# A change to a kernel

A Trainium2 kernel in Tile for eight cores. Each change is traced through the code before it is run; then its result is given, and at the end why.

## The inputs

From the reference program:

~~~python
D_MODEL = 1024
BATCH = 1
SEQ = 256
DEPTH = 4
N_MIXERS = 3
HEAD_DIM = 64
RMS_EPS = 1e-6
NSA_HEADS = 16
NSA_GROUPS = 4
NSA_REP = NSA_HEADS // NSA_GROUPS
NSA_KV = NSA_GROUPS * HEAD_DIM
CMP_BLOCK = 32
CMP_STRIDE = 16
CMP_HIDDEN = 256
SLC_BLOCK = 64
SLC_TOPK = 16
WINDOW = 512
WIN_QBLOCK = 128
NSA_Q_CHUNK = 64
NSA_IN = NSA_HEADS * HEAD_DIM + 6 * NSA_KV + 3 * NSA_HEADS
NSA_SPLITS = [NSA_HEADS * HEAD_DIM + i * NSA_KV for i in range(7)]
MOBA_HEADS = 16
MOBA_BLOCK = 256
MOBA_TOPK = 3
MOBA_Q_CHUNK = 32
CONV_WIDTH = 3
D_FF = -(-8 * D_MODEL // (3 * 256)) * 256
kernel_name = "hybrid_nsa_moba_shortconv_trunk"
_drawn_inputs = setup_float32
def setup_float32(seed: int = 0) -> dict:
    key = jax.random.key(0)
    ks = jax.random.split(key, 20)
    f32 = jnp.float32
    n_a = (DEPTH + 2) // 3
    n_b = (DEPTH + 1) // 3
    n_c = DEPTH // 3
    def w(k, shape, fan_in):
        return jax.random.normal(k, shape, f32) * (fan_in ** -0.5)
    def gain(k, shape):
        return 1.0 + 0.02 * jax.random.normal(k, shape, f32)
    return {
        "x": jax.random.normal(ks[0], (BATCH, SEQ, D_MODEL), f32),
        "norm_mix": gain(ks[1], (DEPTH, D_MODEL)),
        "norm_ffn": gain(ks[2], (DEPTH, D_MODEL)),
        "norm_final": gain(ks[3], (D_MODEL,)),
        "ffn_w_gate": w(ks[4], (DEPTH, D_MODEL, D_FF), D_MODEL),
        "ffn_w_up": w(ks[5], (DEPTH, D_MODEL, D_FF), D_MODEL),
        "ffn_w_down": w(ks[6], (DEPTH, D_FF, D_MODEL), D_FF),
        "nsa_w_in": w(ks[7], (n_a, D_MODEL, NSA_IN), D_MODEL),
        "nsa_w_out": w(ks[8], (n_a, NSA_HEADS * HEAD_DIM, D_MODEL), NSA_HEADS * HEAD_DIM),
        "nsa_cmp_pos_k": 0.1 * jax.random.normal(ks[9], (n_a, CMP_BLOCK, HEAD_DIM), f32),
        "nsa_cmp_pos_v": 0.1 * jax.random.normal(ks[10], (n_a, CMP_BLOCK, HEAD_DIM), f32),
        "nsa_cmp_k_w1": w(ks[11], (n_a, CMP_BLOCK * HEAD_DIM, CMP_HIDDEN), CMP_BLOCK * HEAD_DIM),
        "nsa_cmp_k_w2": w(ks[12], (n_a, CMP_HIDDEN, HEAD_DIM), CMP_HIDDEN),
        "nsa_cmp_v_w1": w(ks[13], (n_a, CMP_BLOCK * HEAD_DIM, CMP_HIDDEN), CMP_BLOCK * HEAD_DIM),
        "nsa_cmp_v_w2": w(ks[14], (n_a, CMP_HIDDEN, HEAD_DIM), CMP_HIDDEN),
        "moba_w_in": w(ks[15], (n_b, D_MODEL, 3 * MOBA_HEADS * HEAD_DIM), D_MODEL),
        "moba_w_out": w(ks[16], (n_b, MOBA_HEADS * HEAD_DIM, D_MODEL), MOBA_HEADS * HEAD_DIM),
        "conv_w_in": w(ks[17], (n_c, D_MODEL, 3 * D_MODEL), D_MODEL),
        "conv_w": w(ks[18], (n_c, CONV_WIDTH, D_MODEL), CONV_WIDTH),
        "conv_w_out": w(ks[19], (n_c, D_MODEL, D_MODEL), D_MODEL),
    }
def setup_float32(seed=0):
    import zlib
    import numpy as np
    out = dict(_drawn_inputs(seed))
    spreads = {}
    factors = {'norm_final': 3.001, 'nsa_cmp_pos_k': 6.399}
    for name, (base, spread) in spreads.items():
        noise = np.random.default_rng([zlib.crc32(name.encode()), seed]).standard_normal(out[name].shape)
        drawn = base * np.exp(spread * noise) if base else spread * noise
        out[name] = __import__('jax').numpy.asarray(drawn.astype(out[name].dtype))
    for name, factor in factors.items():
        out[name] = (out[name] * factor).astype(out[name].dtype)
    return out
def setup_inputs():
    return {k: jnp.asarray(v).astype(jnp.bfloat16) for k, v in setup_float32(0).items()}
~~~

## The kernel

This version passes the check below. Parts that the changes do not touch are left out, as marked.

~~~python
from concourse import mybir
import concourse.bass as bass
BF = mybir.dt.bfloat16
F32 = mybir.dt.float32
AF = mybir.ActivationFunctionType
OP = mybir.AluOpType
AX = mybir.AxisListType
ALL = ("core_a", "core_b", "hbm")
P = 128
NEG = -1e30
EPS = 1e-6
G8 = [list(range(8))]
FT = (128, 128, 96)
GC = 0.7978845608028654
def input_shard_spec():
    return {
# ... lines 17 to 21 left out
        "conv_w_out": (None, None, ALL),
        "conv_w": (None, None, ALL),
        "nsa_cmp_pos_k": (None, "hbm", None),
        "nsa_cmp_pos_v": (None, "hbm", None),
        "nsa_cmp_k_w1": (None, "hbm", None),
        "nsa_cmp_v_w1": (None, "hbm", None),
    }
def bc(ap, shape):
    return ap.to_broadcast(shape)
class Kernel:
    def __init__(self, tc, ins, outs, pools):
        self.tc, self.nc, self.ins, self.outs = tc, tc.nc, ins, outs
        self.wp, self.cp, self.wk, self.ps = pools
# ... lines 35 to 47 stand in the diff
        self.idb = cp.tile([P, P], BF, name="idb")
        self.mask = cp.tile([P, P], BF, name="mask")
        self.maskc = cp.tile([P, 2, 16], BF, name="maskc")
        self.valid = cp.tile([P, 2], F32, name="valid")
        self.ones = cp.tile([P, 1], BF, name="ones")
        self.onesf = cp.tile([P, P], F32, name="onesf")
        nc.vector.memset(self.onesf[:], 1.0)
        self.mhalf = cp.tile([P, 1], F32, name="mhalf")
        nc.vector.memset(self.mhalf[:], -0.5)
        nc.vector.memset(self.ones[:], 1.0 / 1024)
        nc.gpsimd.memset(self.idf[:], 0.0)
        nc.gpsimd.affine_select(out=self.idf[:], in_=self.idf[:], compare_op=OP.not_equal, fill=1.0,
                                base=0, pattern=[[-1, P]], channel_multiplier=1)
        nc.vector.tensor_copy(self.idb[:], self.idf[:])
        nc.gpsimd.memset(self.mask[:], 0.0)
        nc.gpsimd.affine_select(out=self.mask[:], in_=self.mask[:], compare_op=OP.is_ge, fill=NEG,
                                base=0, pattern=[[-1, P]], channel_multiplier=1)
        nc.gpsimd.memset(self.maskc[:], 0.0)
        nc.gpsimd.affine_select(out=self.maskc[:], in_=self.maskc[:], compare_op=OP.is_ge, fill=NEG,
                                base=-31, pattern=[[128, 2], [-16, 16]], channel_multiplier=1)
        nc.gpsimd.memset(self.valid[:], 0.5)
# ... lines 69 to 93 stand in the diff
        w = {}
        goff = (pid // 2) * 64
        for n, i in (("kc", 0), ("vc", 1)):
            w[n] = wp.tile([P, 8, 64], BF, name=f"nsa{n}{l}")
            self.load(w[n][:], src[:, :, bass.ds(goff + (1024 + 256 * i), 64)])
        w["q"] = wp.tile([P, 8, P], BF, name=f"nsaq{l}")
        self.load(w["q"][:], src[:, :, bass.ds(pid * P, P)])
        for n, i in (("ks", 2), ("kw", 4)):
            w[n] = wp.tile([P, 8, 64], BF, name=f"nsa{n}{l}")
            self.load(w[n][:], src[:, :, bass.ds(goff + (1024 + 256 * i), 64)])
        w["w1"] = []
        for i, n in enumerate(("nsa_cmp_k_w1", "nsa_cmp_v_w1")):
            t = wp.tile([P, 8, 256], BF, name=f"nsaw1{i}{l}")
            self.load(t[:], ins[n][l].rearrange("(j p) f -> p j f", p=P))
            w["w1"].append(t)
        w["vg"] = wp.tile([P, 8, 134], BF, name=f"nsavg{l}")
        for j, i in ((0, 3), (1, 5)):
            self.load(w["vg"][:, :, j * 64:(j + 1) * 64], src[:, :, bass.ds(goff + (1024 + 256 * i), 64)])
        for b in range(3):
            self.load(w["vg"][:, :, 128 + 2 * b:130 + 2 * b], src[:, :, bass.ds(pid * 2 + (2560 + 16 * b), 2)])
        w["w2"] = wp.tile([P, 2, 2, 64], BF, name=f"nsaw2{l}")
        for i, n in enumerate(("nsa_cmp_k_w2", "nsa_cmp_v_w2")):
            self.load(w["w2"][:, i], ins[n][l].rearrange("(m p) d -> p m d", p=P))
        w["o"] = wp.tile([P, 8, P], BF, name=f"nsao{l}")
        self.load(w["o"][:], ins["nsa_w_out"][l].rearrange("(r p) f -> p r f", p=P))
        return w
    def load_3(self, name, oname):
        wp, ins, pid = self.wp, self.ins, self.pid
        src = ins[name][0].rearrange("(r p) f -> p r f", p=P)
        w = {}
        for i in range(3):
            w[i] = wp.tile([P, 8, P], BF, name=f"{name}{i}")
            self.load(w[i][:], src[:, :, bass.ds(pid * P + 1024 * i, P)])
        w["o"] = wp.tile([P, 8, P], BF, name=oname)
        self.load(w["o"][:], ins[oname][0].rearrange("(r p) f -> p r f", p=P))
        return w
    def load_ffn(self, i):
        wp, ins = self.wp, self.ins
        w = {}
        for n in ("gate", "up"):
            src = ins["ffn_w_" + n][i].rearrange("(r p) f -> p r f", p=P)
            w[n] = []
            for h in range(2):
                t = wp.tile([P, 4, 352], BF, name=f"{n}{i}{h}")
                self.load(t[:], src[:, 4 * h:4 * h + 4, :])
                w[n].append(t)
        w["down"] = []
        for m, k in enumerate(FT):
            t = wp.tile([P, 1024], BF, name=f"down{i}{m}")
            self.load(t[:k, :], ins["ffn_w_down"][i, m * P:m * P + k, :])
            w["down"].append(t)
        return w
    def prep(self):
        nc, cp = self.nc, self.cp
        pv = self.ppt()
# ... lines 149 to 163 stand in the diff
        self.h = [cp.tile([P, P], F32, name=f"h{t}") for t in range(2)]
        for t in range(2):
            nc.vector.tensor_copy(self.h[t][:], po[:, t * P:(t + 1) * P])
    def first_norm(self, t):
        nc, cp, wk = self.nc, self.cp, self.wk
        sq = wk.tile([P, 1024], BF, name="sqx", tag="k2", bufs=3)
        ss = wk.tile([P, 1], F32, name="ssx", tag="ssx", bufs=2)
        nc.scalar.activation(sq[:], self.x[t][:], AF.Square, accum_out=ss[:])
        ms = wk.tile([P, 1], F32, name="msx", tag="msx", bufs=2)
        nc.vector.tensor_scalar(ms[:], ss[:], 1.0 / 1024, EPS, OP.mult, OP.add)
        rs = cp.tile([P, 1], F32, name=f"rs0{t}")
        nc.gpsimd.tensor_tensor(rs[:], ms[:], self.mhalf[:], OP.pow)
        at = self.atb[6 + t]
        for c in range(2):
            px = self.pbig()
            pxb = px[:].bitcast(BF)
            for r in range(4):
# ... lines 181 to 187 stand in the diff
        nc.vector.tensor_scalar(dg[:], self.idf[:], rs[:], None, OP.mult)
        pr = self.psm()
        nc.tensor.matmul(pr[:, 0:P], self.onesf[:], dg[:], start=True, stop=True)
        rb = wk.tile([P, P], F32, name="rb", tag="rb", bufs=4)
        nc.scalar.copy(rb[:], pr[:, 0:P])
        return rb
    def sem(self):
        s = self.cc.sems[self.nsem]
        self.nsem += 1
        return s
    def gather(self, dst, src, pat="R p f -> S p R f"):
        s = self.sem()
        inc = self.cc.remote_dma_broadcast_einops(dst, src, remote_sem=s, repeat=pat)
        self.cc.wait_inc(s, inc, acquire=[dst])
    def alltoall(self, dst, src):
# ... lines 203 to 222 stand in the diff
        nc.vector.tensor_reduce(ms[:], self.stb[k][:].rearrange("p r f -> p (r f)"), AX.X, OP.add)
        rs = wk.tile([P, 1], F32, name="rs", tag="rs", bufs=4)
        nc.gpsimd.tensor_tensor(rs[:], ms[:], self.mhalf[:], OP.pow)
        return rs
    def proj(self, out, w, at, n=P):
        for r in range(8):
# ... lines 229 to 255 stand in the diff
        scs = []
        for h in range(2):
            sc = self.pbig()
            d = slice(h * 64, h * 64 + 64)
            nc.tensor.matmul(sc[:, 0:nk], self.mqk[d, 0, hs], self.mqk[d, 1, 0:nk], start=True, stop=False)
            scs.append(sc)
        for h in range(2):
            nc.tensor.matmul(scs[h][:, nk - P:nk], self.idb[:], self.mask[:], start=False, stop=True)
        for h in range(2):
            nc.vector.tensor_reduce(nm[:, h:h + 1], scs[h][:, 0:nk], AX.X, OP.max)
        nc.vector.tensor_scalar(nm[:], nm[:], -0.125, None, OP.mult)
        for h in range(2):
            self.softmax_p(scs[h][:, 0:nk], pt[:, h, :], sm, h, nm[:, h:h + 1], 0.125)
        ri = wk.tile([P, 2], F32, name="ri", tag="ri", bufs=2)
# ... lines 270 to 300 stand in the diff
        nc.vector.tensor_tensor(self.z[:, o0:o0 + P], bcu[:, 1, :], bcu[:, 2, :], OP.mult)
        y = wk.tile([P, P], F32, name="y", tag="y", bufs=2)
        cw = self.gall
        nc.vector.tensor_scalar(y[:], self.z[:, o0 - 2:o0 - 2 + P], cw[:, 72:73], None, OP.mult)
# ... lines 305 to 312 stand in the diff
        s["qk"] = cp.tile([P, 3, 256], BF, name=f"qk{l}")
        s["v"] = cp.tile([P, 2, P], BF, name=f"v{l}")
        s["hid"] = cp.tile([P, 2, 2, 16], BF, name=f"hid{l}")
        s["kcT"] = cp.tile([P, 2, 16], BF, name=f"kcT{l}")
# ... lines 317 to 335 stand in the diff
            nc.vector.tensor_tensor(
                kb[d].rearrange("p i c j -> p i (c j)"),
                pcv[d].rearrange("p i (m a) -> p i m a", a=2)[:, :, :, par],
# ... lines 339 to 345 stand in the diff
            for m in range(2):
                for j in range(8):
# ... lines 348 to 363 stand in the diff
            nc.tensor.matmul(pv[:, 0:134], at[:, r, :], w["vg"][:, r, :], start=(r == 0), stop=(r == 7))
        nc.scalar.activation(s["v"][:, t, :], pv[:, 0:P], AF.Copy, scale=rs[:])
        rh = wk.tile([P, 1], F32, name="rh", tag="rh", bufs=2)
# ... lines 367 to 380 stand in the diff
        scs = []
        for h in range(2):
            sc = self.pbig()
            d = slice(h * 64, h * 64 + 64)
            scv = sc[:, 0:2 * nk].rearrange("p (x k) -> p x k", x=2)
            for x in range(2):
                nc.tensor.matmul(scv[:, x, :], s["qk"][d, 0, hs], s["qk"][d, 1 + x, 0:nk], start=True, stop=False)
                nc.tensor.matmul(scv[:, x, nk - P:nk], self.idb[:], self.mask[:], start=False, stop=True)
            scs.append(scv)
        nmv = nms[:, 2:6].rearrange("p (x h) -> p x h", h=2)
        for h in range(2):
            nc.vector.tensor_reduce(nmv[:, :, h], scs[h], AX.X, OP.max)
        nc.vector.tensor_scalar(nms[:, 2:6], nms[:, 2:6], -0.125, None, OP.mult)
        for h in range(2):
            for x in range(2):
                c = 2 + 2 * x + h
                self.softmax_p(scs[h][:, x, :], pts[x][:, h, :], sms, c, nms[:, c:c + 1], 0.125)
        pid = self.vpid
        base = (pid // 2) * 2
        n0, n1 = (0, 7) if t == 0 else (7, 15)
        n = n1 - n0
        pre = wk.tile([P, 4, 8], F32, name="pre", tag="pre", bufs=2)
        cr = [c[:].rearrange("p r (a c) -> p r a c", c=8) for c in self.crb[l]]
        if t == 0:
            nc.vector.tensor_tensor(pre[:, :, 0:7].unsqueeze(1), cr[0][:, bass.ds(base, 1), :, 0:7],
                                    cr[0][:, bass.ds(base + 1, 1), :, 1:8], OP.add)
        else:
            nc.vector.tensor_tensor(pre[:, :, 0:1].unsqueeze(1), cr[0][:, bass.ds(base, 1), :, 7:8],
                                    cr[1][:, bass.ds(base + 1, 1), :, 0:1], OP.add)
            nc.vector.tensor_tensor(pre[:, :, 1:8].unsqueeze(1), cr[1][:, bass.ds(base, 1), :, 0:7],
                                    cr[1][:, bass.ds(base + 1, 1), :, 1:8], OP.add)
        pr = pre[:, :, 0:n]
        gl = wk.tile([P, 4, 8], F32, name="gl", tag="gl", bufs=2)
        nc.vector.tensor_tensor(gl[:, :, 0:n], pr, pr, OP.mult)
        nc.vector.tensor_scalar(gl[:, :, 0:n], gl[:, :, 0:n], 0.044715, 1.0, OP.mult, OP.add)
# ... lines 416 to 432 stand in the diff
        nc.tensor.matmul(sc[:, 0:32], self.idb[:], bc(self.maskc[:, t, :].unsqueeze(1), [P, 2, 16]), start=False, stop=True)
        nc.vector.tensor_reduce(nms[:, 0:2], scv, AX.X, OP.max)
        nc.vector.tensor_scalar(nms[:, 0:2], nms[:, 0:2], -0.125, None, OP.mult)
        ptc = wk.tile([P, 2, 16], BF, name="ptc", tag="ptc", bufs=2)
        for h in range(2):
            self.softmax_p(scv[:, h, :], ptc[:, h, 0:ncmp], sms, h, nms[:, h:h + 1], 0.125)
        f = wk.tile([P, 6], F32, name="f", tag="f", bufs=2)
        nc.vector.reciprocal(f[:], sms[:])
        nc.vector.scalar_tensor_tensor(f[:], gt[:], 1.0, f[:], OP.add, OP.mult)
        for x in range(2):
            for h in range(2):
                c = 2 + 2 * x + h
# ... lines 445 to 500 stand in the diff
                m = c * 4 + q
                for k, K in enumerate(FT):
# ... lines 503 to 524 stand in the diff
        for r in range(8):
            nc.tensor.transpose(px[:, r * P:(r + 1) * P], self.atb[k % 8][:, r, :], self.idb[:])
# ... lines 527 to 534 stand in the diff
        self.orb = [cp.tile([P, 8, P], BF, name=f"orb{k}") for k in range(4)]
# ... lines 536 to 543 stand in the diff
        W["m2"] = self.load_3("conv_w_in", "conv_w_out")
# ... lines 545 to 589 stand in the diff
        tc.sbuf_pool(name="c", bufs=1) as cp,
        tc.sbuf_pool(name="k", bufs=2) as wk,
        tc.psum_pool(name="ps", bufs=1) as ps,
    ):
        Kernel(tc, ins, outs, (wp, cp, wk, ps)).run()
~~~

## The check

Each version is built for the chip and then run in the instruction-level simulator with its race detector on. The run must end, and the outputs must be finite and agree with the reference within bounds. A version can fail by a data race, a semaphore race, a deadlock, NaN or inf, wrong values, a read of memory that it has not written, or a refusal by the build. The simulator fills memory that was never written with NaN and refuses most reads of bytes that still belong to an earlier tile. Tile gives a tile its slot at its first write; tiles of one tag take their slots in the order in which the code first writes them, while other ready work may be reordered; a deadlock over slots is found when the kernel is built.

## Change 1, to the kernel above

~~~diff
--- before.py
+++ after.py
@@ -35,13 +35,13 @@
         self.nsem = 0
         self.xt = {}
     def pj(self):
-        return self.ps.tile([P, 512], F32, name="pj", tag="pj", bufs=2)
+        return self.ps.tile([P, 512], F32, name="pj", tag="pj", bufs=3)
     def pbig(self):
         return self.ps.tile([P, 512], F32, name="pb", tag="pb", bufs=3)
     def psm(self):
         return self.ps.tile([P, 512], F32, name="psm", tag="psm", bufs=2)
     def ppt(self):
-        return self.ps.tile([P, 1024], BF, name="ppt", tag="ppt", bufs=1)
+        return self.ps.tile([P, 1024], BF, name="pb", tag="pb", bufs=3)
     def consts(self):
         nc, cp = self.nc, self.cp
         self.idf = cp.tile([P, P], F32, name="idf")
@@ -69,25 +69,43 @@
         nc.gpsimd.affine_select(out=self.valid[:], in_=self.valid[:], compare_op=OP.is_ge, fill=0.0,
                                 base=-31, pattern=[[128, 2]], channel_multiplier=1)
     def load(self, out, in_):
+        n = 1
+        for d in out.shape:
+            n *= d
+        run = in_.shape[-1] * 2
+        us = n * 2 / (180e3 if run < 512 else 330e3)
+        self.queue.append((out, in_, us))
+    def load_now(self, out, in_):
         return self.nc.sync.dma_start(out=out, in_=in_)
+    def flush(self, us, after=None):
+        self.credit += us
+        while self.queue and self.credit > 0:
+            out, in_, t = self.queue.pop(0)
+            d = self.nc.sync.dma_start(out=out, in_=in_)
+            if after is not None:
+                self.tc.add_manual_dep(d.ins, after.ins.name, mybir.DependencyInfo(
+                    mybir.DependencyClass.Sync, mybir.DependencyReason.DATA), reason="behind the send")
+            self.credit -= t
+        if not self.queue:
+            self.credit = 0.0
     def load_first(self):
         nc, cp, ins = self.nc, self.cp, self.ins
         pid = self.pid = nc.sync.partition_id()
         self.x = [cp.tile([P, 1024], BF, name=f"x{t}") for t in range(2)]
         self.xo = cp.tile([P, 2, P], BF, name="xo")
-        for t in range(2):
-            self.load(self.x[t][:], ins["x"][0, t * P:(t + 1) * P, :])
-        self.load(self.xo[:], ins["x"][0].rearrange("(h p) d -> p h d", p=P)[:, :, bass.ds(pid * P, P)])
         self.vec = cp.tile([75, P], BF, name="vec")
-        self.load(self.vec[0:32, :], ins["norm_mix"].rearrange("i (r p) -> (i r) p", p=P))
-        self.load(self.vec[32:64, :], ins["norm_ffn"].rearrange("i (r p) -> (i r) p", p=P))
-        self.load(self.vec[64:72, :], ins["norm_final"].rearrange("(r p) -> r p", p=P))
-        self.load(self.vec[72:75, :], ins["conv_w"][0])
         self.posr = cp.tile([32, P], BF, name="posr")
-        for l in range(2):
-            for i, n in enumerate(("nsa_cmp_pos_k", "nsa_cmp_pos_v")):
-                self.load(self.posr[l * 16 + i * 8:l * 16 + i * 8 + 8, :],
-                          ins[n][l].rearrange("(j a) d -> j (a d)", a=2))
+        self.load_now(self.x[0][:], ins["x"][0, 0:P, :])
+        self.load_now(self.vec[0:32, :], ins["norm_mix"].rearrange("i (r p) -> (i r) p", p=P))
+        self.load_now(self.x[1][:], ins["x"][0, P:2 * P, :])
+        self.load_now(self.vec[32:64, :], ins["norm_ffn"].rearrange("i (r p) -> (i r) p", p=P))
+        self.load_now(self.vec[64:72, :], ins["norm_final"].rearrange("(r p) -> r p", p=P))
+        self.load_now(self.vec[72:75, :], ins["conv_w"][0])
+    def load_first2(self):
+        ins, pid = self.ins, self.pid
+        for i, n in enumerate(("nsa_cmp_pos_k", "nsa_cmp_pos_v")):
+            self.load_now(self.posr[i * 16:i * 16 + 16, :], ins[n].rearrange("l (j a) d -> (l j) (a d)", a=2))
+        self.load_now(self.xo[:], ins["x"][0].rearrange("(h p) d -> p h d", p=P)[:, :, bass.ds(pid * P, P)])
     def load_nsa(self, l):
         wp, ins, pid = self.wp, self.ins, self.pid
         src = ins["nsa_w_in"][l].rearrange("(r p) f -> p r f", p=P)
@@ -149,15 +167,16 @@
         nc.tensor.transpose(pv[:, 0:75], self.vec[:], self.idb[0:75, 0:75])
         self.gall = cp.tile([P, 75], F32, name="gall")
         nc.vector.tensor_copy(self.gall[:], pv[:, 0:75])
-        pid = nc.vector.partition_id()
-        self.vpid = pid
+        self.vpid = nc.vector.partition_id()
         self.gown = cp.tile([P, 9], F32, name="gown")
         nc.vector.tensor_copy(self.gown[:].unsqueeze(2),
-                              self.gall[:, 0:72].rearrange("p (i r) -> p i r", r=8)[:, :, bass.ds(pid, 1)])
+                              self.gall[:, 0:72].rearrange("p (i r) -> p i r", r=8)[:, :, bass.ds(self.vpid, 1)])
+    def prep2(self):
+        nc, cp = self.nc, self.cp
         pp = self.ppt()
         nc.tensor.transpose(pp[:, 0:32], self.posr[:], self.idb[0:32, 0:32])
         self.post = cp.tile([P, 2, 2, 8], F32, name="post")
-        nc.vector.tensor_copy(self.post[:].rearrange("p l i j -> p (l i j)"), pp[:, 0:32])
+        nc.vector.tensor_copy(self.post[:].rearrange("p i l j -> p (i l j)"), pp[:, 0:32])
         po = self.ppt()
         for t in range(2):
             nc.tensor.transpose(po[:, t * P:(t + 1) * P], self.xo[:, t, :], self.idb[:])
@@ -181,7 +200,7 @@
                 nc.tensor.transpose(pxb[:, r * P:(r + 1) * P], self.x[t][:, (4 * c + r) * P:(4 * c + r + 1) * P], self.idb[:])
             nc.vector.tensor_tensor(at[:, 4 * c:4 * c + 4, :], pxb[:, 0:512].rearrange("p (r f) -> p r f", r=4),
                                     bc(self.gall[:, 4 * c:4 * c + 4].unsqueeze(2), [P, 4, P]), OP.mult)
-        return at, rs, self.bcast_rs(rs)
+        return at, rs
     def bcast_rs(self, rs):
         nc, wk = self.nc, self.wk
         dg = wk.tile([P, P], F32, name="dg", tag="dg", bufs=2)
@@ -203,20 +222,22 @@
         s = self.sem()
         inc = self.cc.remote_dma_broadcast_einops(dst, src, remote_sem=s, rearrange="R p S f -> S p R f")
         self.cc.wait_inc(s, inc, acquire=[dst])
-    def publish(self, t, gi, hn):
-        nc, wk, k = self.nc, self.wk, self.npub
+    def publish(self, t, gi):
+        nc, wk, k, hn = self.nc, self.wk, self.npub, self.h[t]
         self.npub += 1
+        self.pub[t] = k
         hg = wk.tile([P, P], BF, name="hg", tag="hg", bufs=4)
         nc.scalar.activation(hg[:], hn[:], AF.Copy, scale=self.gown[:, gi:gi + 1])
         self.gather(self.atb[k % 8][:], hg[:])
         sq = wk.tile([P, P], BF, name="sq", tag="sq", bufs=2)
         nc.scalar.activation(sq[:], hn[:], AF.Square)
+        yield 0.9, 0.03
         pq = self.psm()
         nc.tensor.matmul(pq[:, 0:1], sq[:], self.ones[:], start=True, stop=True)
         st = wk.tile([P, 1], F32, name="st", tag="st", bufs=4)
-        nc.vector.tensor_scalar(st[:], pq[:, 0:1], EPS / 8, None, OP.add)
+        i = nc.vector.tensor_scalar(st[:], pq[:, 0:1], EPS / 8, None, OP.add)
         self.gather(self.stb[k][:], st[:])
-        return k
+        self.flush(self.quota, i)
     def norm_in(self, k):
         nc, wk = self.nc, self.wk
         ms = wk.tile([P, 1], F32, name="ms", tag="ms", bufs=4)
@@ -229,27 +250,32 @@
             self.nc.tensor.matmul(out, w(r), at[:, r, :], start=(r == 0), stop=(r == 7))
     def softmax_p(self, scores, pt, sums, col, nm, scale):
         self.nc.scalar.activation(pt, scores, AF.Exp, bias=nm, scale=scale, accum_out=sums[:, col:col + 1])
-    def send_o(self, t, o):
+    def send_o(self, t, o, inst):
         k = self.no
         self.no += 1
         self.gather(self.orb[k % 4][:], o)
+        self.flush(self.quota, inst)
         return k
-    def moba(self, t, w, at, rs, rb):
+    def moba(self, t, w, at, rs):
         nc, wk, cp = self.nc, self.wk, self.cp
         if t == 0:
             self.mqk = cp.tile([P, 2, 256], BF, name="mqk")
             self.mv = cp.tile([P, 2, P], BF, name="mv")
         hs = slice(t * P, (t + 1) * P)
         nk = P * (t + 1)
+        yield 2.6, 1.06
         ps = self.pj()
         psv = ps[:, 0:256].rearrange("p (i f) -> p i f", i=2)
         for i in range(2):
             self.proj(psv[:, i, :], lambda r: w[i][:, r, :], at)
-        nc.vector.tensor_tensor(self.mqk[:, :, hs], psv, bc(rb[:].unsqueeze(1), [P, 2, P]), OP.mult)
+        yield 0.0, 0.7
         pv = self.pj()
         for r in range(8):
             nc.tensor.matmul(pv[:, 0:P], at[:, r, :], w[2][:, r, :], start=(r == 0), stop=(r == 7))
+        rb = self.bcast_rs(rs)
+        nc.vector.tensor_tensor(self.mqk[:, :, hs], psv, bc(rb[:].unsqueeze(1), [P, 2, P]), OP.mult)
         nc.scalar.activation(self.mv[:, t, :], pv[:, 0:P], AF.Copy, scale=rs[:])
+        yield 0.5, 0.3
         nm = wk.tile([P, 2], F32, name="nm", tag="nm", bufs=2)
         pt = wk.tile([P, 2, nk], BF, name="pt", tag="pt", bufs=4)
         sm = wk.tile([P, 2], F32, name="sm", tag="sm", bufs=2)
@@ -270,31 +296,37 @@
         nc.vector.reciprocal(ri[:], sm[:])
         for h in range(2):
             nc.vector.tensor_scalar(pt[:, h, :], pt[:, h, :], ri[:, h:h + 1], None, OP.mult)
+        yield 1.8, 0.3
         ptp = self.ppt()
         nb = t + 1
         for h in range(2):
             for b in range(nb):
                 i = h * nb + b
                 nc.tensor.transpose(ptp[:, i * P:(i + 1) * P], pt[:, h, b * P:(b + 1) * P], self.idb[:])
-        pts = wk.tile([P, 4, P], BF, name="pts", tag="pts", bufs=4)
+        pts = wk.tile([P, 8, P], BF, name="pts", tag="pts", bufs=2)
         nc.vector.tensor_copy(pts[:, 0:2 * nb, :], ptp[:, 0:2 * nb * P].rearrange("p (i f) -> p i f", f=P))
+        yield 0.5, 0.3
         po = self.psm()
         for h in range(2):
             for b in range(nb):
                 nc.tensor.matmul(po[h * 64:h * 64 + 64, 0:P], self.mv[:, b, h * 64:h * 64 + 64], pts[:, h * nb + b, :],
                                  start=(b == 0), stop=(b == nb - 1))
         o = wk.tile([P, P], BF, name="o", tag="o", bufs=4)
-        nc.scalar.copy(o[:], po[:, 0:P])
-        return self.send_o(t, o[:])
-    def conv(self, t, w, at, rs, rb):
+        i = nc.scalar.copy(o[:], po[:, 0:P])
+        return self.send_o(t, o[:], i)
+    def conv(self, t, w, at, rs):
         nc, wk, cp = self.nc, self.wk, self.cp
         if t == 0:
             self.z = cp.tile([P, 258], F32, name="z")
             nc.vector.memset(self.z[:, 0:2], 0.0)
+        yield 2.6, 1.06
         ps = self.pj()
         psv = ps[:, 0:384].rearrange("p (i f) -> p i f", i=3)
-        for i in (1, 2, 0):
+        for i in (1, 2):
             self.proj(psv[:, i, :], lambda r: w[i][:, r, :], at)
+        yield 0.0, 0.7
+        self.proj(psv[:, 0, :], lambda r: w[0][:, r, :], at)
+        rb = self.bcast_rs(rs)
         bcu = wk.tile([P, 3, P], F32, name="bcu", tag="bcu", bufs=1)
         nc.vector.tensor_tensor(bcu[:], psv, bc(rb[:].unsqueeze(1), [P, 3, P]), OP.mult)
         o0 = 2 + t * P
@@ -305,8 +337,8 @@
         nc.vector.scalar_tensor_tensor(y[:], self.z[:, o0 - 1:o0 - 1 + P], cw[:, 73:74], y[:], OP.mult, OP.add)
         nc.vector.scalar_tensor_tensor(y[:], self.z[:, o0:o0 + P], cw[:, 74:75], y[:], OP.mult, OP.add)
         o = wk.tile([P, P], BF, name="o", tag="o", bufs=4)
-        nc.vector.tensor_tensor(o[:], y[:], bcu[:, 0, :], OP.mult)
-        return self.send_o(t, o[:])
+        i = nc.vector.tensor_tensor(o[:], y[:], bcu[:, 0, :], OP.mult)
+        return self.send_o(t, o[:], i)
     def nsa_alloc(self, l):
         cp = self.cp
         s = {}
@@ -317,19 +349,23 @@
         self.nc.vector.memset(s["kcT"][:], 0.0)
         s["vct"] = cp.tile([16, 64], BF, name=f"vct{l}")
         return s
-    def nsa1(self, t, l, w, at, rs, rb):
+    def nsa(self, t, l, w, at, rs, first):
         nc, wk = self.nc, self.wk
         if t == 0:
             self.ns = self.nsa_alloc(l)
         s = self.ns
         hs = slice(t * P, (t + 1) * P)
+        if not first:
+            yield 2.6, 1.06
         pc = self.pj()
         pcv = pc[:, 0:256].rearrange("p (i f) -> p i f", i=2)
         for i, n in enumerate(("kc", "vc")):
-            for half in range(2):
-                for r in range(8):
-                    nc.tensor.matmul(pcv[half * 64:half * 64 + 64, i, :], w[n][:, r, :], at[:, r, :],
-                                     start=(r == 0), stop=(r == 7))
+            self.proj(pcv[:, i, :], lambda r: bc(w[n][:, r, :].unsqueeze(1), [P, 2, 64]), at)
+        yield 0.0, 0.1
+        ps = self.pj()
+        psv = ps[:, 0:384].rearrange("p (i f) -> p i f", i=3)
+        self.proj(psv[:, 0, :], lambda r: w["q"][:, r, :], at)
+        rb = self.bcast_rs(rs)
         kb = wk.tile([P, 2, 8, 8], F32, name="kb", tag="kb", bufs=2)
         for par in range(2):
             d = slice(par * 64, par * 64 + 64)
@@ -339,7 +375,11 @@
                 bc(rb[d].rearrange("p (m a) -> p m a", a=2)[:, :, par].unsqueeze(1), [64, 2, 64]), OP.mult)
         kbb = wk.tile([P, 2, 8, 8], BF, name="kbb", tag="kbb", bufs=2)
         for i in range(2):
-            nc.vector.tensor_tensor(kbb[:, i], kb[:, i], bc(self.post[:, l, i, :].unsqueeze(1), [P, 8, 8]), OP.add)
+            nc.vector.tensor_tensor(kbb[:, i], kb[:, i], bc(self.post[:, i, l, :].unsqueeze(1), [P, 8, 8]), OP.add)
+        yield 0.0, 1.1
+        for i, n in ((1, "ks"), (2, "kw")):
+            self.proj(psv[:, i, :], lambda r: bc(w[n][:, r, :].unsqueeze(1), [P, 2, 64]), at)
+        yield 0.3, 1.0
         pm = self.psm()
         pmv = pm[:, 0:32].rearrange("p (i m c) -> p i m c", i=2, m=2)
         for i in range(2):
@@ -348,16 +388,10 @@
                     nc.tensor.matmul(pmv[:, i, m, :], w["w1"][i][:, j, m * P:(m + 1) * P], kbb[:, i, :, j],
                                      start=(j == 0), stop=(j == 7))
         cpay = wk.tile([P, 32], F32, name="cpay", tag="cpay", bufs=2)
-        nc.vector.tensor_copy(cpay[:], pm[:, 0:32])
+        i = nc.vector.tensor_copy(cpay[:], pm[:, 0:32])
         self.gather(self.crb[l][t][:], cpay[:])
-        ps = self.pj()
-        psv = ps[:, 0:384].rearrange("p (i f) -> p i f", i=3)
-        self.proj(psv[:, 0, :], lambda r: w["q"][:, r, :], at)
-        for i, n in ((1, "ks"), (2, "kw")):
-            for half in range(2):
-                for r in range(8):
-                    nc.tensor.matmul(psv[half * 64:half * 64 + 64, i, :], w[n][:, r, :], at[:, r, :],
-                                     start=(r == 0), stop=(r == 7))
+        self.flush(self.quota, i)
+        yield 0.0, 0.6
         nc.vector.tensor_tensor(s["qk"][:, :, hs], psv, bc(rb[:].unsqueeze(1), [P, 3, P]), OP.mult)
         pv = self.pj()
         for r in range(8):
@@ -367,14 +401,10 @@
         nc.vector.tensor_scalar(rh[:], rs[:], 0.5, None, OP.mult)
         gt = wk.tile([P, 6], F32, name="gt", tag="gt", bufs=2)
         nc.scalar.activation(gt[:], pv[:, P:134], AF.Tanh, scale=rh[:])
-        return gt
-    def nsa2(self, t, l, w, gt):
-        nc, wk = self.nc, self.wk
-        s = self.ns
-        hs = slice(t * P, (t + 1) * P)
         nk = P * (t + 1)
         nb = t + 1
         ncmp = 7 if t == 0 else 15
+        yield 0.1, 0.5
         sms = wk.tile([P, 6], F32, name="sms", tag="sms", bufs=2)
         nms = wk.tile([P, 6], F32, name="nms", tag="nms", bufs=2)
         pts = [wk.tile([P, 2, nk], BF, name="pt", tag="pt", bufs=4) for _ in range(2)]
@@ -416,17 +446,18 @@
         nc.vector.tensor_tensor(gl[:, :, 0:n], gl[:, :, 0:n], pr, OP.mult)
         nc.scalar.activation(gl[:, :, 0:n], gl[:, :, 0:n], AF.Tanh, scale=GC)
         nc.vector.scalar_tensor_tensor(s["hid"][:].rearrange("p i m c -> p (i m) c")[:, :, n0:n1], gl[:, :, 0:n], 1.0, pr, OP.add, OP.mult)
+        yield 3.0, 0.25
         pk = self.psm()
-        for half in range(2):
-            for m in range(2):
-                nc.tensor.matmul(pk[half * 64:half * 64 + 64, 0:ncmp], w["w2"][:, 0, m, :], s["hid"][:, 0, m, 0:ncmp],
-                                 start=(m == 0), stop=(m == 1))
+        for m in range(2):
+            nc.tensor.matmul(pk[:, 0:ncmp], bc(w["w2"][:, 0, m, :].unsqueeze(1), [P, 2, 64]), s["hid"][:, 0, m, 0:ncmp],
+                             start=(m == 0), stop=(m == 1))
         for m in range(2):
             nc.tensor.matmul(pk[0:ncmp, 64:128], s["hid"][:, 1, m, 0:ncmp], w["w2"][:, 1, m, :], start=(m == 0), stop=(m == 1))
         for h in range(2):
             d = slice(h * 64, h * 64 + 64)
             nc.vector.tensor_scalar(s["kcT"][d, h, 0:ncmp], pk[d, 0:ncmp], 0.5, None, OP.mult)
         nc.vector.tensor_scalar(s["vct"][0:ncmp, :], pk[0:ncmp, 64:128], 0.5, None, OP.mult)
+        yield 0.4, 0.1
         sc = self.psm()
         scv = sc[:, 0:32].rearrange("p (h k) -> p h k", h=2)[:, :, 0:ncmp]
         nc.tensor.matmul(sc[:, 0:32], s["qk"][:, 0, hs], s["kcT"][:].rearrange("p h c -> p (h c)"), start=True, stop=False)
@@ -445,56 +476,66 @@
                 nc.vector.tensor_scalar(pts[x][:, h, :], pts[x][:, h, :], f[:, c:c + 1], 0.5, OP.mult, OP.mult)
         for h in range(2):
             nc.vector.tensor_scalar(ptc[:, h, 0:ncmp], ptc[:, h, 0:ncmp], f[:, h:h + 1], self.valid[:, t:t + 1], OP.mult, OP.mult)
-        po = self.psm()
-        pT = []
+        yield 1.8, 0.6
+        ptp = self.ppt()
         for x in range(2):
-            ptp = self.ppt()
             for h in range(2):
                 for b in range(nb):
-                    i = h * nb + b
+                    i = (x * 2 + h) * nb + b
                     nc.tensor.transpose(ptp[:, i * P:(i + 1) * P], pts[x][:, h, b * P:(b + 1) * P], self.idb[:])
-            tt = wk.tile([P, 4, P], BF, name="pts", tag="pts", bufs=4)
+        pT = wk.tile([P, 2, 4, P], BF, name="pts", tag="pts", bufs=2)
+        for x in range(2):
             eng = nc.vector.tensor_copy if x == 0 else nc.scalar.copy
-            eng(tt[:, 0:2 * nb, :], ptp[:, 0:2 * nb * P].rearrange("p (i f) -> p i f", f=P))
-            pT.append(tt)
-        ptp = self.ppt()
-        for h in range(2):
-            nc.tensor.transpose(ptp[0:ncmp, h * P:(h + 1) * P], ptc[:, h, 0:ncmp], self.idb[:])
+            eng(pT[:, x, 0:2 * nb, :], ptp[:, x * 2 * nb * P:(x + 1) * 2 * nb * P].rearrange("p (i f) -> p i f", f=P))
+        ptp2 = self.ppt()
+        for h in range(2):
+            nc.tensor.transpose(ptp2[0:ncmp, h * P:(h + 1) * P], ptc[:, h, 0:ncmp], self.idb[:])
         tcm = wk.tile([16, 2, P], BF, name="tcm", tag="tcm", bufs=2)
-        nc.vector.tensor_copy(tcm[0:ncmp], ptp[0:ncmp, 0:256].rearrange("p (i f) -> p i f", f=P))
+        nc.vector.tensor_copy(tcm[0:ncmp], ptp2[0:ncmp, 0:256].rearrange("p (i f) -> p i f", f=P))
+        yield 0.6, 0.5
+        po = self.psm()
         for h in range(2):
             out = po[h * 64:h * 64 + 64, 0:P]
             for x in range(2):
                 for b in range(nb):
-                    nc.tensor.matmul(out, s["v"][:, b, x * 64:x * 64 + 64], pT[x][:, h * nb + b, :],
+                    nc.tensor.matmul(out, s["v"][:, b, x * 64:x * 64 + 64], pT[:, x, h * nb + b, :],
                                      start=(x == 0 and b == 0), stop=False)
             nc.tensor.matmul(out, s["vct"][0:ncmp, :], tcm[0:ncmp, h, :], start=False, stop=True)
         o = wk.tile([P, P], BF, name="o", tag="o", bufs=4)
-        nc.scalar.copy(o[:], po[:, 0:P])
-        return self.send_o(t, o[:])
+        i = nc.scalar.copy(o[:], po[:, 0:P])
+        return self.send_o(t, o[:], i)
     def out_proj(self, t, w, ok, gi):
         nc, wk = self.nc, self.wk
+        yield 2.5, 0.53
         pw = self.psm()
         for r in range(8):
             nc.tensor.matmul(pw[:, 0:P], w["o"][:, r, :], self.orb[ok % 4][:, r, :], start=(r == 0), stop=(r == 7))
         nc.vector.tensor_tensor(self.h[t][:], pw[:, 0:P], self.h[t][:], OP.add)
-        return self.publish(t, gi, self.h[t])
-    def ffn1(self, t, w, at, rb):
+        yield from self.publish(t, gi)
+    def ffn(self, t, w, at, rs, gi):
         nc, wk = self.nc, self.wk
         hid = wk.tile([P, 3, P], BF, name="hidf", tag="hidf", bufs=2)
+        pss = []
         for m, M in enumerate(FT):
+            yield (2.6 if m == 0 else 0.0), 1.06
             ps = self.pj()
+            pss.append(ps)
             for i, n in enumerate(("gate", "up")):
                 for r in range(8):
                     nc.tensor.matmul(ps[:M, i * P:(i + 1) * P], w[n][r // 4][:, r % 4, m * P:m * P + M], at[:, r, :],
                                      start=(r == 0), stop=(r == 7))
-            gs = wk.tile([P, P], F32, name="gs", tag="gs", bufs=3)
-            nc.vector.tensor_tensor(gs[:M], ps[:M, 0:P], rb[:M], OP.mult)
-            th = wk.tile([P, P], F32, name="th", tag="th", bufs=3)
-            nc.scalar.activation(th[:M], gs[:M], AF.Tanh, scale=0.5)
-            nc.vector.scalar_tensor_tensor(gs[:M], th[:M], 1.0, gs[:M], OP.add, OP.mult)
-            nc.vector.tensor_tensor(hid[:M, m, :], gs[:M], ps[:M, P:2 * P], OP.mult)
+            if m == 1:
+                rb = self.bcast_rs(rs)
+            for j in {0: (), 1: (0, 1), 2: (2,)}[m]:
+                J, ps = FT[j], pss[j]
+                gs = wk.tile([P, P], F32, name="gs", tag="gs", bufs=3)
+                nc.vector.tensor_tensor(gs[:J], ps[:J, 0:P], rb[:J], OP.mult)
+                th = wk.tile([P, P], F32, name="th", tag="th", bufs=3)
+                nc.scalar.activation(th[:J], gs[:J], AF.Tanh, scale=0.5)
+                nc.vector.scalar_tensor_tensor(gs[:J], th[:J], 1.0, gs[:J], OP.add, OP.mult)
+                nc.vector.tensor_tensor(hid[:J, j, :], gs[:J], ps[:J, P:2 * P], OP.mult)
         ao = wk.tile([P, 8, P], BF, name="ao", tag="k2", bufs=3)
+        yield 1.2, 1.6
         for c in range(2):
             pd = self.pbig()
             for q in range(4):
@@ -503,22 +544,22 @@
                     nc.tensor.matmul(pd[:, q * P:(q + 1) * P], w["down"][k][:K, m * P:(m + 1) * P], hid[:K, k, :],
                                      start=(k == 0), stop=(k == 2))
             eng = nc.scalar.copy if c == 0 else nc.vector.tensor_copy
-            eng(ao[:, c * 4:c * 4 + 4, :], pd[:].rearrange("p (q f) -> p q f", q=4))
+            i = eng(ao[:, c * 4:c * 4 + 4, :], pd[:].rearrange("p (q f) -> p q f", q=4))
         k = self.nar
         self.nar += 1
         self.alltoall(self.arb[k % 4][:], ao[:])
-        return k
-    def ffn2(self, t, k, rb, gi):
-        nc, wk = self.nc, self.wk
+        self.flush(self.quota, i)
+        yield 2.6, 0.53
         pw = self.psm()
         for r in range(8):
             nc.tensor.matmul(pw[:, 0:P], self.idb[:], self.arb[k % 4][:, r, :], start=(r == 0), stop=(r == 7))
         tmp = wk.tile([P, P], F32, name="ftmp", tag="ftmp", bufs=2)
         nc.vector.scalar_tensor_tensor(tmp[:], pw[:, 0:P], 0.5, rb[:], OP.mult, OP.mult)
         nc.vector.tensor_tensor(self.h[t][:], tmp[:], self.h[t][:], OP.add)
-        return self.publish(t, gi, self.h[t])
+        yield from self.publish(t, gi)
     def final(self, t, k):
         nc, wk = self.nc, self.wk
+        yield 2.6, 0.5
         rs = self.norm_in(k)
         ot = wk.tile([P, 1024], BF, name="ot", tag="k2", bufs=3)
         px = self.ppt()
@@ -527,8 +568,46 @@
         nc.scalar.activation(ot[:, 0:512], px[:, 0:512], AF.Copy, scale=rs[:])
         nc.vector.tensor_scalar(ot[:, 512:1024], px[:, 512:1024], rs[:], None, OP.mult)
         nc.sync.dma_start(out=self.outs[0][0, t * P:(t + 1) * P, :], in_=ot[:])
+    def chain(self, t):
+        W = self.W
+        for l in range(4):
+            w = W[f"m{l}"]
+            if l == 0:
+                yield 0.0, 1.0
+                at, rs = self.first_norm(t)
+                if t == 1:
+                    self.prep2()
+            else:
+                at, rs = self.atb[self.pub[t] % 8], self.norm_in(self.pub[t])
+            if l in (0, 3):
+                ok = yield from self.nsa(t, l // 3, w, at, rs, l == 0)
+            elif l == 1:
+                ok = yield from self.moba(t, w, at, rs)
+            else:
+                ok = yield from self.conv(t, w, at, rs)
+            yield from self.out_proj(t, w, ok, 4 + l)
+            at, rs = self.atb[self.pub[t] % 8], self.norm_in(self.pub[t])
+            yield from self.ffn(t, W[f"f{l}"], at, rs, l + 1 if l < 3 else 8)
+        yield from self.final(t, self.pub[t])
+    def interleave(self):
+        pe, gens, ready, cost = 0.0, [self.chain(0), self.chain(1)], {}, {}
+        for t in range(2):
+            lat, cost[t] = next(gens[t])
+            ready[t] = lat + 0.5 * t
+        while ready:
+            t = min(ready, key=lambda i: (max(ready[i], pe), ready[i], i))
+            pe = max(pe, ready[t]) + cost[t]
+            try:
+                lat, cost[t] = next(gens[t])
+                ready[t] = pe + lat
+            except StopIteration:
+                del ready[t]
     def run(self):
         tc, nc, cp = self.tc, self.nc, self.cp
+        E = mybir.EngineType
+        self.queue, self.credit, self.quota = [], 0.0, 1.9
+        self.pub = [None, None]
+        self.npub = self.no = self.nar = 0
         self.load_first()
         self.consts()
         self.atb = [cp.tile([P, 8, P], BF, name=f"atb{k}") for k in range(8)]
@@ -536,8 +615,11 @@
         self.arb = [cp.tile([P, 8, P], BF, name=f"arb{k}") for k in range(4)]
         self.stb = [cp.tile([P, 8, 1], F32, name=f"stb{k}") for k in range(16)]
         self.crb = [[cp.tile([P, 8, 32], F32, name=f"crb{l}{t}") for t in range(2)] for l in range(2)]
-        W = {}
+        shared = [x[:] for x in self.atb + self.orb + self.arb + self.stb + self.crb[0] + self.crb[1]]
+        W = self.W = {}
         W["m0"] = self.load_nsa(0)
+        self.credit = -1e-3
+        nq = len(self.queue)
         W["f0"] = self.load_ffn(0)
         W["m1"] = self.load_3("moba_w_in", "moba_w_out")
         W["f1"] = self.load_ffn(1)
@@ -545,45 +627,18 @@
         W["f2"] = self.load_ffn(2)
         W["m3"] = self.load_nsa(1)
         W["f3"] = self.load_ffn(3)
-        self.prep()
-        shared = [x[:] for x in self.atb + self.orb + self.arb + self.stb + self.crb[0] + self.crb[1]]
-        self.npub = self.no = self.nar = 0
+        rest, self.queue = self.queue[nq:], self.queue[:nq]
         with tc.collective(replica_groups=G8, shared_outs=shared, sems=52) as cc:
             self.cc = cc
-            pub = [None, None]
-            for l in range(4):
-                w = W[f"m{l}"]
-                ok = [None, None]
-                cur = []
-                for t in range(2):
-                    if l == 0:
-                        at, rs, rb = self.first_norm(t)
-                    else:
-                        at = self.atb[pub[t] % 8]
-                        rs = self.norm_in(pub[t])
-                        rb = self.bcast_rs(rs)
-                    cur.append((at, rs, rb))
-                    if l in (0, 3):
-                        cur[t] = self.nsa1(t, l // 3, w, at, rs, rb)
-                    elif l == 1:
-                        ok[t] = self.moba(t, w, at, rs, rb)
-                    else:
-                        ok[t] = self.conv(t, w, at, rs, rb)
-                if l in (0, 3):
-                    for t in range(2):
-                        ok[t] = self.nsa2(t, l // 3, w, cur[t])
-                for t in range(2):
-                    pub[t] = self.out_proj(t, w, ok[t], 4 + l)
-                w = W[f"f{l}"]
-                ak, rbs = [None, None], [None, None]
-                for t in range(2):
-                    rs = self.norm_in(pub[t])
-                    rbs[t] = self.bcast_rs(rs)
-                    ak[t] = self.ffn1(t, w, self.atb[pub[t] % 8], rbs[t])
-                for t in range(2):
-                    pub[t] = self.ffn2(t, ak[t], rbs[t], l + 1 if l < 3 else 8)
-            for t in range(2):
-                self.final(t, pub[t])
+            with tc.manual_schedule(engines={E.PE, E.Pool, E.SP}):
+                for out, in_, _ in self.queue[:2]:
+                    self.load_now(out, in_)
+                self.load_first2()
+                for out, in_, _ in self.queue[2:]:
+                    self.load_now(out, in_)
+                self.queue = rest
+                self.prep()
+                self.interleave()
 def kernel(tc, ins, outs):
     with (
         tc.sbuf_pool(name="w", bufs=1) as wp,
~~~

### Trace

1. Hunks in order.
 - Pools: `pj` goes from 2 to 3 slots, and `ppt` joins tag `pb` (3 slots).
 - `load` now queues; `load_now` and `flush` issue DMAs.
 - `load_first` is split, and `posr` rows are reordered.
 - `prep` is split into `prep` and `prep2`; `post` is viewed as `p i l j`.
 - `first_norm` no longer returns `rb`.
 - `publish`, `moba`, `conv`, `nsa`, `out_proj`, `ffn` and `final` become generators.
 - Doubled-column `bc` weights replace the half loops.
 - `pts` becomes [P,8,P] with 2 slots.
 - `chain` and `interleave` choose program order.
 - `run` wraps the work in `tc.manual_schedule` for PE, Pool and SP.

2. PSUM space. `pj` 3 + `pb` 3 + `psm` 2 = 8 banks. A [P,1024] bf16 tile is 2048 bytes, one bank. The Trainium skill's PSUM page gives 8 banks of 2 KiB, so the fit is exact.

3. SBUF: `pts` was 4 × 1024 B and is now 2 × 2048 B, so it does not grow. `posr`, `post` and `vec` keep their sizes. No space question remains.

4. Position rows. `ins[n].rearrange("l (j a) d -> (l j) (a d)", a=2)` must have 2·(rows/2) = 16 rows of 128. The shard spec gives `(None, "hbm", None)`; the old code wrote 8 rows per l from `(j a)`, so 16 rows exist per core, and l·8+j lies at even pitch (l stride 1024 elements = 8·128), so the merge is valid. Rows are i·16+l·8+j, and `post` [P,2,2,8] as `i l j` matches. The reader is `self.post[:, i, l, :]`. Consistent.

5. Who writes `xo` and `posr` before they are read? `load_first2` is called in `run` before `prep` and `interleave`. `prep2` reads them within chain 1. `h[t]` is created in `prep2`; is it used first in `out_proj` of chain 0? `interleave` primes both generators to the first `yield 0.0, 1.0`: ready 0.0 and 0.5. Trip 1 picks t=0, pe=1.0, and runs `first_norm(0)`, then nsa with first=True through kc/vc to `yield 0.0, 0.1`: ready[0]=1.0. Trip 2 has keys (max(1.0,1.0),1.0,0) and (1.0,0.5,1), so t=1 wins: `first_norm(1)`, `prep2`, then nsa(1). So `prep2` runs before chain 0 reads `self.post`, which comes after its `yield 0.0, 0.1`. Both `post` and `h` exist in time.

6. The t=0/t=1 shared names. `self.ns` is assigned at t=0 at the start of nsa and read as `s = self.ns` at t=1. In layer 3 t=1 could reach nsa before t=0 only if it overtook it. Likewise `mqk` and `z` are allocated at t=0. t=0 starts ahead and both chains have equal costs, with ties favouring the smaller ready. Alternation keeps t=0 in front. In trip 2 t=1 passes to its own `0.1` yield at pe=2.0, ready 2.0; next t=0 has (2.0,1.0), so t=0 goes: q, kb, `yield 0.0,1.1`, pe=2.1, ready 2.1. Then t=1 (2.1,2.0): pe 2.2. Then t=0 (2.2,2.1): pe 3.3; t=1 pe 4.4; t=0 ready 3.6 goes to 5.4. The chain then keeps t=0 first at each shared stage: equal latencies and FIFO by ready preserve order.

7. Does t=1 read t=0 data written earlier in program order? `s["qk"][:, 1+x, 0:nk]` at t=1 needs t=0's copy, which comes in a stage earlier than t=1's own same stage. `hid` columns 0:7 come from t=0 too, and `kcT`/`vct` for t=1 rewrite 0:15. Does t=0's read of `kcT` come before t=1's write? t=0: kcT at one stage, reads it in the next (`yield 0.4, 0.1` later). t=1 could write `kcT[.,0:15]` between. The t=0 matmul takes the whole `kcT`, but `scv` uses 0:7 columns, and columns 0:6 are recomputed equal. `vct[0:ncmp]` likewise. Extra columns are outside `scv`. Values stay right, and Tile orders the dependencies.

8. The `crb` pieces. At t=1 `cr[0]` and `cr[1]` are both read; t=0's gather is issued before t=1's stage. At t=0 only `cr[0]` columns 0:7 and 1:8 are read. Closed.

9. Half loops replaced: lhsT is `bc(w[n][:, r, :].unsqueeze(1), [P,2,64])`, free shape 2×64 with step 0. Is it legal for a stationary operand? The partition step is dim 0, and later dims are plain element steps. The passing code has the step-0 broadcast as a moving operand only: `bc(self.maskc[...])`. For stationary, the TensorE page lists FWL's column step from −1023 to 1024 and says the compiler turns it on for 128 weights; a two-dim pattern is not stated. `proj` then writes `pcv[:, i, :]` [P,128] from a 128-column stationary. Both halves hold the same 64 outputs, as before. For `pk[:, 0:ncmp]` the output is 128 × ncmp, then `pk[0:ncmp, 64:128]` starts with start=True in the same bank. That clears bits for quadrant 0 only after the first group has ended, and data remain. Fine.

10. The start flags in `ps`: three groups in one bank, each complete before the next begins (q, ks, kw; gate, up). In `conv` groups 1, 2, then 0. No open groups interleave. The attention `sc` with x=0 then x=1 also closes each group. In the `po` output, h=0 and h=1 lie on different quadrants. Closed.

11. Slot order under manual PE order. Can a tag wait on a tile released only by a later PE instruction? Take `pj`, 3 slots. nsa holds `pc` until kb, `ps` until the `qk` copy, `pv` briefly. With both chains: trip 1 takes pc0; trip 2 takes pc1; trip 3 takes ps0 and then reads pc0 (kb), freeing it. Trip 4: ps1 takes pc0's slot, and kb1 frees pc1. Trips 5 and 6: ks/kw for each. Then `qk` at t=0 frees ps0; `pv` takes pc1's slot, then t=1's `pv` follows. No excess.

12. `ffn`: ps m=0 is held until `rb` in m=1, so a chain holds m0 and m1 at once. If both chains interleave: t0m0, t1m0, t0m1 (3 slots; then rb and evacuation of 0 and 1 follow at the same stage), t1m1 reuses t0's m0. Its release needs `rb`, a PE matmul issued before t1m1 in order. Good. Mixed with nsa or moba of the other chain: at most pc and ps of one (2 held, or 1), plus m0 (1) = 3. Chain t=1 in nsa layer 3 with t=0 in layer 3's ffn: t=0 is separated by attention and two gathers, while t=1 trails by only a stage or two. The nsa pj hold ends with the `qk` stage, and t=0's ffn lies roughly 10 µs of latency later, so no overlap appears.

13. `pb`, 3 slots: attention takes two sc tiles, freed by the exps in the same segment; `ppt` is freed in segment. In `nsa` `scs` are both held inside one segment, with no PE in between needing a third. `first_norm` uses px one by one. `final` one. In `prep2`, `pp` and `po`. Closed. `psm` 2: `bcast_rs`, `publish`, `sc`, `pm`, `pk`, `po` are all evacuated in their segment.

14. `wk` tags across yields. `pts` bufs=2: each chain holds one between transpose and PV. `pt` bufs=4: nsa holds two per chain. `sms`, `f` and `gt` have 2, one per chain. `rb` has 4 and `rs` 4: `rs` is held from `norm_in` until used; at most one per chain. `k2` has 3: `ao`, `sqx`, `ot`. `hidf` 2. `gs` and `th` 3, released in segment; `bcu` 1, released in segment. `hg` 4 and `st` 4 wait on DMA only.

15. `flush` inside a manually ordered SP queue: `d` depends on `after`, the last producer behind the send. `after` is a Vector or Scalar instruction whose inputs precede. Could a weight load be issued after its reader? Total weights: f0 gate+up+down. Per core gate 1024·352·2 = 721 KB at 330e3 → 2.18 µs, three → 6.55; moba four × 0.79 = 3.2; conv 3.2; ffn ×4 = 26.2; nsa about 1.5+0.8+0.36+6.4-like parts. `run = shape[-1]*2`; q rows of 256 B are below 512 so use 180e3: 262 KB → 1.46 µs; so moba is 4×1.46 = 5.8, conv 5.8. kc, vc, ks, kw 0.73 each = 2.9; vg parts 0.73×2 + small; w1 1.6 each. nsa total about 10.5. Sum: 26.2+5.8+5.8+10.5 = 48.

16. Flushes, each 1.9: layer 0 per t: crb, send_o, publish, alltoall, publish. Up to first ffn0 use: crb ×2, send_o ×2, publish ×2 = about 11.4 credit at the least by t=0's ffn with t=1 one behind (9.5). f0 needs 6.55: loaded. m1 by 12.4: two alltoalls and a publish give 15.2 or more. f1 by 18.9: plus publish, send_o ×2, publish → above 20.9. m2 at 24.7: plus alltoall ×2, publish → 28. f2 31.3: 34. m3 about 41.8: 41 with overshoot, since a load pops whenever credit is above 0. The early parts (kc, vc) load first in m3, and o last, so the later crb flushes cover it. f3 48: crb ×2, send_o ×2, publish add 9.5, giving about 50. Ample, and the order kc, vc, q, ks, kw, w1, vg, w2, o matches use.

17. If a load were issued after its reader in program order, the read would meet unwritten memory; step 16 leaves the thinnest margin at m3: after layer 2 t=0's publish, flushes are 28 (layers 0 and 1: 2×3+... ). Recount: layer 0 has 10 flushes, layers 1 and 2 have 8 each: 26 total, less t=1's last publish = 25 × 1.9 = 47.5, against 41.8. Comfortable, and credit starts at −1e-3.

18. Weight tiles are single (`bufs=1`, unique names), so no load waits on a release. The first-load split `queue[:2]` issues kc and vc, then the rest of nsa0; `rest` starts at f0.

19. Receive buffers: atb k%8 with `first_norm` using 6 and 7; publishes 0..15 take k in order. Publish k=6 overwrites atb[6], last read in layer 0's mixer, on this core and on every peer. A peer sending k=6 has passed gathers that needed this core's layer 0 output, so the read is over. orb k%4: a send two layers later likewise. arb k%4 alike. Interleaving is the same on all cores, so `self.npub` and `sem` numbers agree. Semaphores: 16 publishes × 2 = 32, send_o 8, alltoall 8, crb 4 = 52, equal to `sems=52`.

20. `publish` assigns `self.npub` before its yield, and k is local, so `stb[k]` is right. `final` uses `self.pub[t]`, set. The closure `lambda r: w[n]...` is consumed inside `proj` at once. `i` reused in nsa: `i = nc.vector.tensor_copy` after the loops. In ffn `for i, n` and later `i = eng(...)` after use. `pss` shadows `ps` harmlessly.

21. Weighing: every new order closes. The riskiest new access is the weight read behind queued loads, closed by the credit sums of step 17; the stationary broadcast and the manual-order slot waits stay possible refusals (H, D), neither shown. The forecast is a pass, with deadlock the main residual doubt.

Verdict before the run: it passes the check (chance of passing: 77 in 100).

### Result

The version was refused by the build.

~~~text
AssertionError: matmul: the stationary operand (lhsT) lowers to [[512, 128], [0, 2], [1, 64]], which must be a [K, M] pattern with exactly one free dimension (got 3 dims including the partition dim); slice or rearrange lhsT so its free dims merge (the compiler back end: "RHS AP can only have one free dimension")
~~~

## Trying a fix

The build refuses a stationary operand that lowers to `[[512, 128], [0, 2], [1, 64]]`. Row step 512 is 8 × 64, the row of the `kc`, `vc`, `ks` and `kw` tiles; `[0, 2], [1, 64]` is the doubling by `bc`. Steps 0 and 1 cannot merge, so two free dimensions remain where one is allowed. Step 9 asked whether this was legal and left it open. The first such line reached is the change's `proj` call for `kc` and `vc`; those for `ks`/`kw` and `w2` have the same form. A repair can fill both 64-partition halves from one-free-dimension weights. Half loops over the plain slices do so at all three places, without doubled weight tiles that would need SBUF and further loads.

~~~diff
--- before.py
+++ after.py
@@ -361,5 +361,6 @@
         pcv = pc[:, 0:256].rearrange("p (i f) -> p i f", i=2)
         for i, n in enumerate(("kc", "vc")):
-            self.proj(pcv[:, i, :], lambda r: bc(w[n][:, r, :].unsqueeze(1), [P, 2, 64]), at)
+            for half in range(2):
+                self.proj(pcv[half * 64:half * 64 + 64, i, :], lambda r: w[n][:, r, :], at)
         yield 0.0, 0.1
         ps = self.pj()
@@ -379,5 +380,6 @@
         yield 0.0, 1.1
         for i, n in ((1, "ks"), (2, "kw")):
-            self.proj(psv[:, i, :], lambda r: bc(w[n][:, r, :].unsqueeze(1), [P, 2, 64]), at)
+            for half in range(2):
+                self.proj(psv[half * 64:half * 64 + 64, i, :], lambda r: w[n][:, r, :], at)
         yield 0.3, 1.0
         pm = self.psm()
@@ -449,7 +451,8 @@
         yield 3.0, 0.25
         pk = self.psm()
-        for m in range(2):
-            nc.tensor.matmul(pk[:, 0:ncmp], bc(w["w2"][:, 0, m, :].unsqueeze(1), [P, 2, 64]), s["hid"][:, 0, m, 0:ncmp],
-                             start=(m == 0), stop=(m == 1))
+        for half in range(2):
+            for m in range(2):
+                nc.tensor.matmul(pk[half * 64:half * 64 + 64, 0:ncmp], w["w2"][:, 0, m, :], s["hid"][:, 0, m, 0:ncmp],
+                                 start=(m == 0), stop=(m == 1))
         for m in range(2):
             nc.tensor.matmul(pk[0:ncmp, 64:128], s["hid"][:, 1, m, 0:ncmp], w["w2"][:, 1, m, :], start=(m == 0), stop=(m == 1))
~~~

All three stationary operands become `[P, 64]` slices with one free dimension, and each accumulation group closes before the next starts in its bank. The passing version wrote the same halves. No tile, slot count, load or yield changes, so the interleaved order stays as traced. The refusal came early in the build, so it may hide a fault in the manual schedule, the waits behind sends or the slots; those counts close in the trace, which makes a pass likelier than not. Chance of passing: 75 in 100.

The patched version passed the check.

The run confirms that the plain slices build and pass the check; the patched version was not run on a chip. The patch cures the fault for the check at all three places, and no other place needs mending. It gives up the change's single doubled-column pass there: 68 matmuls per token half and NSA layer instead of 34. "Further loads" is not necessary for doubled tiles: an on-chip copy could fill them. No run tested the three hunks separately.

## Why change 1 failed

The deciding rule comes from the build's message: lhsT must be a [K, M] pattern with exactly one free dimension, and here the broadcast's repeat cannot merge with the columns. The message shows a rule of the build; it does not show a limit of the chip. Before the change, each half took a plain 64-column slice with one contiguous free run.

On a chip. The build refuses this version, so no program exists and nothing reaches a chip.

The trace in hindsight. Step 9 quoted the very operand, asked "Is it legal for a stationary operand?", and noted that the step-0 broadcast in the passing code, `bc(self.maskc[...])`, is a moving operand. Its only answer was "later dims are plain element steps". That settles which partitions an operand reaches, not how many free dimensions a stationary one may have.

After "a two-dim pattern is not stated" the step moved on to outputs and start flags. Step 21 then said "every new order closes" and left a refusal as a residue below deadlock. Writing out the steps and counts would have shown two dimensions that cannot merge, where the removed loops had one.

Step 16's "41 with overshoot" for m3, below its need of 41.8, was an undercount. Step 17's 25 × 1.9 = 47.5 corrects it. Step 15's "about 10.5" for an NSA layer is also low: its loads sum to 10.9, so m3 is complete at about 42.2, still below 47.5. In step 20 it is `J, ps = FT[j], pss[j]` that rebinds `ps`; `pss` shadows nothing. Neither slip bears on the refusal.

To carry over. When a change puts a broadcast or rearranged view into a matmul's stationary operand, write out its step and count pairs and check that the free dimensions merge into one. A broadcast that builds as the moving operand does not show this.
